# A change to a kernel

A Trainium2 kernel in raw Bass. Each change is traced through the code before it is run; then its result is given, and at the end why.

## The inputs

From the reference program:

~~~python
D_MODEL = 1024
BATCH = 1
SEQ = 256
DEPTH = 2
N_HEADS = 16
HEAD_DIM = D_MODEL // N_HEADS
N_MIXERS = 2
GRID_W = 64
NA_ROWS = 8
NA_COLS = 16
DIL_GROUPS = ((128, 1), (512, 4), (2048, 16))
N_GROUPS = len(DIL_GROUPS)
BAND_BLOCK = 128
D_FF = -(-8 * D_MODEL // (3 * 256)) * 256
RMS_EPS = 1e-6
NEG_INF = -1e30
N_A_LAYERS = (DEPTH + 1) // 2
N_B_LAYERS = DEPTH // 2
DEPTH_2 = 1
CTX_LEN = 256
N_MOD = 6
ADA_SCALE = 0.5
LN_EPS = 1e-5
DN_ALPHA = (2 * DEPTH_2) ** 0.25
DN_BETA = (8 * DEPTH_2) ** -0.25
SSD_HEADS = 8
SSD_HEAD_DIM = 64
SSD_INNER = SSD_HEADS * SSD_HEAD_DIM
SSD_GROUPS = 2
SSD_STATE = 128
SSD_CONV = 3
SSD_CHUNK = 128
SSD_XBC = SSD_INNER + 2 * SSD_GROUPS * SSD_STATE
RWKV_HEADS = 4
RWKV_HEAD_DIM = 64
RWKV_WIDTH = RWKV_HEADS * RWKV_HEAD_DIM
RWKV_DECAY_LORA = 64
RWKV_ICLR_LORA = 64
RWKV_GATE_LORA = 128
RWKV_COLS = 3 * RWKV_WIDTH + 2 * RWKV_DECAY_LORA + 2 * RWKV_ICLR_LORA + RWKV_GATE_LORA
RWKV_LNX_EPS = 64e-5
GLA_HEADS = 4
GLA_KEY_DIM = 32
def setup_inputs(seed=0):
    out = dict(first_inputs(seed))
    for name, value in second_inputs(seed + 1).items():
        if name != "x":
            out[name + "_2"] = value
    return out
def setup_inputs(seed=0):
    import zlib
    import numpy as np
    out = dict(_drawn_inputs(seed))
    spreads = {}
    factors = {'ctx_2': 16.051,
     'c_ctx_2': 5.481,
     'ada_b_2': 2.754,
     'ssd_conv_b_2': 56.67,
     'ssd_dt_bias_2': 37.24,
     'ssd_a_log_2': 30.752,
     'ssd_d_2': 170.854,
     'ssd_norm_w_2': 45.488,
     'rwkv_mu_2': 3.347,
     'rwkv_w0_2': 11.426,
     'rwkv_w2_2': 58.982,
     'rwkv_a0_2': 8.0,
     'rwkv_a2_2': 7.732,
     'rwkv_kk_2': 200.0,
     'rwkv_ka_2': 6.956,
     'rwkv_rk_2': 5.953,
     'rwkv_lnx_w_2': 200.0,
     'rwkv_lnx_b_2': 200.0,
     'gla_gu_2': 17.46,
     'gla_gb_2': 24.003,
     'gla_norm_w_2': 200.0,
     'ln2_b_2': 2.804}
    for name, (base, spread) in spreads.items():
        noise = np.random.default_rng([zlib.crc32(name.encode()), seed]).standard_normal(out[name].shape)
        drawn = base * np.exp(spread * noise) if base else spread * noise
        out[name] = jnp.asarray(drawn.astype(out[name].dtype))
    for name, factor in factors.items():
        out[name] = (out[name] * factor).astype(out[name].dtype)
    return out
~~~

## The kernel

This version passes the check below. Parts that the changes do not touch are left out, as marked.

~~~python
from contextlib import ExitStack
import numpy as np
import concourse.bass as bass
from concourse import mybir
F32 = mybir.dt.float32
F32R = mybir.dt.float32r
I32 = mybir.dt.int32
BF16 = mybir.dt.bfloat16
ALU = mybir.AluOpType
ACT = mybir.ActivationFunctionType
X = mybir.AxisListType.X
P = 128
# ... lines 13 to 16 left out
NT = SEQ // P
# ... lines 18 to 20 left out
HD = 64
# ... lines 22 to 98 left out
SECOND_USE = {
# ... lines 100 to 106 left out
    "spare_rows": ("gl_sums", 2), "mx_up": ("gl_lev", 14), "mx_hid": ("gl_q_n", 14), "mx_silu": ("gl_k_n", 14),
# ... lines 108 to 114 left out
def constants():
# ... lines 116 to 169 left out
    for d in range(2):
        own = [fm[9 * d + 2], fm[9 * d + 1], p == i] + fm[9 * d + 3:9 * d + 9]
        blocks += [m.reshape(P, 2, HD)[np.arange(P), np.arange(P) // HD] for m in own]
    blocks = np.concatenate([m.astype(np.float32) for m in blocks], 1)
    fm = np.concatenate([fm[0], fm[9]], 1).astype(np.float32)
    own = np.arange(SEQ) % 64
    tok = 4 * own + np.arange(SEQ) // 64
# ... lines 177 to 193 left out
def program(nc, d, out, names):
    ctx = ExitStack()
    sems = {}
    def S(name):
        name = SECOND_USE.get(name, (name, 0))[0]
        if name not in sems:
            sems[name] = ctx.enter_context(nc.semaphore(name))
        return sems[name]
    def at(name, n):
        return S(name), SECOND_USE.get(name, (name, 0))[1] + n
# ... lines 204 to 808 left out
    def dil_pe(pe):
# ... lines 810 to 833 left out
        def scores(q):
# ... lines 835 to 843 left out
            for k in range(2):
                for y in range(2):
                    for x in range(2):
                        r, o = slice(HD * x, HD * x + HD), (x + y) % 2
                        own = slice(t * P + HD * o, t * P + HD * o + HD)
                        g = 1 + (k + o) % 2
                        ins = pe.matmul(psum[HD * o:HD * o + HD, 2 * (q % 2) + x, SEQ + HD * k:SEQ + HD * k + HD],
                                        qt[r, g, hp, own], kt[r, g, hp, own], start=True, stop=True)
# ... lines 852 to 1943 left out
    spare = aT.rearrange("p a b -> p (a b)")
    rk_mask = spare[:, 0:1152].rearrange("p (d n i) -> p d n i", d=2, n=9)
    ur = [spare[:, 1152 + 256 * q:1408 + 256 * q] for q in range(2)]
    st = [spare[:, 1664 + 128 * q:1792 + 128 * q].rearrange("p (a i) -> p a i", a=2) for q in range(2)]
    faded = [hid.rearrange("p a b -> p (a b)")[:, 128 * q:128 * q + 128].rearrange("p (a i) -> p a i", a=2) for q in range(2)]
    bon = spare[:, 1920:1928].rearrange("p (t h) -> p t h", t=NT)
# ... lines 1950 to 2419 left out
    def y_lo_pair(k):
        return y_lo[k // 2][:, 2 * (k % 2):2 * (k % 2) + 2, :]
    def out_turn_pe(pe, k, b):
        if k == 2:
            pe.wait_ge(S("o_T"), 2)
        for j, c in enumerate(OUT_PAIRS[k]):
            for t in range(NT):
                ins = pe.transpose(bank(b, P, j * SEQ + t * P), xn[:, t, c * P:(c + 1) * P], ident)
        ins.then_inc(S("o_turned"), 1)
    def out_w_act(act, i, h):
        n, at_h = W_OUT + i, slice(1024 * h, 1024 * h + 1024)
        act.wait_ge(S(f"slot_loaded{n % SLOTS}"), 16 * (n // SLOTS + 1))
        act.activation(out_hi[i][:, 0, at_h], ring[:, n % SLOTS, at_h], ACT.Copy).then_inc(S("w_hi"), 1)
    def out_turned_act(act, k, b):
        c = OUT_PAIRS[k][0]
        act.wait_ge(S("o_turned"), k + 1)
        act.activation(y_hi[:, c:c + 2, :], bank(b).rearrange("p (c s) -> p c s", c=2), ACT.Copy).then_inc(S("o_T"), 1)
        if k == 2:
            act.wait_ge(S("x_split"), X_NO["wo2"] + 1)
        if k < 3:
            act.activation(y_plain[k % 2], bank(b), ACT.Copy).then_inc(S("o_T"), 1)
    def out_early_act(act):
        for h in range(2):
            out_w_act(act, 0, h)
        act.wait_ge(S("rk_T"), 4 * LEVELS)
        beside = iter([(i, h) for i in range(1, 4) for h in range(2)])
        for k in range(7):
            fade_act(act, k)
            if k < 3:
                out_turned_act(act, k, 3 + k % 2)
            for i, h in (next(beside, (4, 0)) for _ in range(1 if k < 3 else 2)):
                if i < 4:
                    out_w_act(act, i, h)
    def out_early_pool(pool):
        def lo(i):
            n = W_OUT + i
            pool.wait_ge(S("w_hi"), W_BASE + 2 * i + 2)
            pool.tensor_tensor(out_lo[i][:, 0, :], ring[:, n % SLOTS, :], out_hi_f[i][:, 0, :], ALU.subtract
                               ).then_inc(S("w_split"), 1)
        lo(0)
        for k in range(3):
            c = OUT_PAIRS[k][0]
            pool.wait_ge(S("o_T"), 2 * k + 2)
            pool.tensor_tensor(y_lo_pair(k), y_plain[k % 2].rearrange("p (c s) -> p c s", c=2), y_hi_f[:, c:c + 2, :],
                               ALU.subtract).then_inc(S("x_split"), 1)
        for i in range(1, 4):
            lo(i)
    def wo_part(pe, i, t, pairs, first, last):
        w = [a[:, 0, :].rearrange("p (c w) -> p c w", c=KC) for a in (out_hi[i], out_lo[i])]
        o, tok = banks(4 + 2 * t, 2)[:, 256 * i:256 * i + 256], slice(t * P, (t + 1) * P)
        for k in pairs:
            for m, c in enumerate(OUT_PAIRS[k]):
                ins = split_product(pe, o, (y_hi[:, c, tok], y_lo_pair(k)[:, m, tok]), [a[:, c, :] for a in w],
                                    first and i % 2 == 0 and (k, m) == (0, 0), last and m == 1, skip_group_check=True)
        return ins
    def wo_pe(pe):
        pe.wait_ge(S("rk_bonus"), 3)
        pe.wait_ge(S("x_split"), X_NO["wo2"] + 3)
        for i in range(4):
            pe.wait_ge(S("w_split"), W_BASE + i + 1)
            wo_part(pe, i, 0, (0, 1, 2), True, False)
        pe.wait_ge(S("rk_kr"), 3)
        out_turn_pe(pe, 3, 1)
        wo_part(pe, 0, 1, (0, 1, 2), True, False)
        pe.wait_ge(S("x_split"), X_NO["wo2"] + 4)
        for i in range(4):
            ins = wo_part(pe, i, 0, (3,), False, True)
        ins.then_inc(S("rows_first"), 1)
        for i in range(1, 4):
            wo_part(pe, i, 1, (0, 1, 2), True, False)
        for i in range(4):
            wo_part(pe, i, 1, (3,), False, True).then_inc(S("item_used"), 1)
    def wo_act(act):
        out_turned_act(act, 3, 1)
        ln_load(act, 0)
        act.dma_start(router_w, d["router_w_2"][0].rearrange("(p c) e -> p c e", p=P)).then_inc(S("router_in"), 16)
    def wo_dve(dve):
        c = OUT_PAIRS[3][0]
        dve.wait_ge(S("o_T"), 7)
        dve.tensor_tensor(y_lo_pair(3), bank(1).rearrange("p (c s) -> p c s", c=2), y_hi_f[:, c:c + 2, :],
                          ALU.subtract).then_inc(S("x_split"), 1)
    MOE = W_OUT + 4
# ... lines 2502 to 2508 stand in the diff
    xr_lo_f, xr_lo = both("xr_lo", top[0] + NT * D, NT * KC, P)
    top[0] += 2 * NT * D
    xg = alloc(2, KC, 2 * P)
    ln_w = [xg.rearrange("p a b c -> p (a b c)")[:, 0:D], aT.rearrange("p a b -> p (a b)")[:, 0:D]]
    ln_b = [xg.rearrange("p a b c -> p (a b c)")[:, D:2 * D], aT.rearrange("p a b -> p (a b)")[:, D:2 * D]]
    one_hot_at = top[0]
    one_hot_f, one_hot = zip(*(both(f"one_hot{q}", one_hot_at + q * 512, NT, 2 * P) for q in range(2)))
    slot_is = [mem[:, one_hot_at + 256 * q:one_hot_at + 256 * (q + 1)].bitcast(BF16).rearrange(
        "p (x t j) -> p x t j", x=2, t=NT) for q in range(2)]
    top[0] = one_hot_at + 1024
    rows_at = [top[0], hid_at, rwkv_bottom, rwkv_bottom + D]
    x_in_rows = [[mem[:, a:a + D] for a in rows_at[2 * q:2 * q + 2]] for q in range(2)]
    top[0] += D
    x_rows = nc.dram_tensor("x_rows", (SEQ, D), F32).ap()
    set_at = (ring_at, MEM - 6 * SLOT)
    assert top[0] <= set_at[1]
    w_up = [[mem[:, a + 2 * SLOT * x:a + 2 * SLOT * (x + 1)].rearrange("p (a c n) -> p a c n", a=2, c=KC)
             for x in range(2)] for a in set_at]
    w_down = [[mem[:, a + SLOT * (4 + x):a + SLOT * (5 + x)].rearrange("p (c n) -> p c n", c=2) for x in range(2)]
              for a in set_at]
    w_rows = [[mem[:, a + SLOT * q:a + SLOT * (q + 1)] for q in range(6)] for a in set_at]
    y = xn
    y_rows = nc.dram_tensor("y_rows", ((EXPERTS + SPARES) * OWN, D), F32).ap()
    taken_at = ([rwkv_bottom + n * D for n in range(4)]
                + [rwkv_bottom + 2 * NT * D + n * D for n in range(2)] + [base_top + 128 + n * D for n in range(2)]
                + [set_at[0] + n * D for n in range(8)])
    taken = [mem[:, a:a + D] for a in taken_at]
    def round_of(r, t):
        return [(7 - 2 * r - m, taken[4 * r + 2 * t + m]) for m in range(2)]
    def taken_done(r, t):
        return f"y_taken{(5 * t, 1, 2, 3 + t)[r]}"
    sil = gain_b[:, 0:256]
    hid_tok = gain_b[:, 256:512]
    hid_T = gain_b[:, 512:768].rearrange("p (c j) -> p c j", c=2)
    top[0] = base_top + (27312 - 25080)
    router_w = vrow[:, 0:KC * EXPERTS].rearrange("p (c e) -> p c e", c=KC)
    scores = alloc(NT, EXPERTS)
    sel = alloc(NT, EXPERTS)
    picked = alloc(NT, EXPERTS)
    g8 = alloc(NT, EGROUPS, 8)
    gr = alloc(NT, 64)
    g_eq = alloc(NT, 64)
    gate = alloc(NT, EXPERTS)
    place = alloc(NT, EXPERTS)
    gateT = alloc(SEQ)
    placeT = alloc(SEQ)
    spare_place = alloc(NT, SPARES)
    spare_gate = alloc(NT, SPARES)
    spare_of = alloc(SPARES)
    spare_less = alloc(SPARES)
    spare_row = alloc(SPARES, dt=I32)
    slot_at = alloc(2 * BATCHES, dt=I32)
    slot_to = alloc(2 * BATCHES, dt=I32)
    slot_none = alloc(2)
    PLAIN = 4
    FILLS = (SPARES + EXPERTS) * OWN // 256
    tok_code = alloc(NT // 2, dt=BF16)
    gs = alloc(NT, EGROUPS)
    g_in = alloc(NT, EGROUPS)
    g_out = alloc(NT, EGROUPS)
    t8 = alloc(NT, 8)
    w_sum = alloc(NT)
    spare_n = alloc(4)
    first_row = gr[:, 1, :]
    out_row = sel
    row8 = alloc(NT, TOP_K)
    row8_at = alloc(NT, TOP_K, dt=I32)
    gate8 = alloc(NT, TOP_K)
    hit = gr[:, 0, :]
    own_row = g_eq[:, 0, :]
    assert top[0] <= base_top + (29360 - 25080), top[0]
    def ln_load(act, k):
        for dst, n in ((ln_w[k], f"ln{k + 1}_w_2"), (ln_b[k], f"ln{k + 1}_b_2")):
            act.dma_start(dst, d[n].to_broadcast([P, D])).then_inc(S("ln_rows"), 16)
    def out_ln_act(act):
        root_table(act)
        for t in range(NT):
            act.wait_ge(S("row_var"), 1 + t)
            act.activation(stat[:, 1, t:t + 1], stat[:, 0, 2 * t + 1:2 * t + 2], ACT.Sqrt, bias=ln_eps
                           ).then_inc(S("row_root"), 1)
# ... lines 2589 to 2672 left out
    def router_dve(dve):
# ... lines 2674 to 2680 left out
        for t in range(NT):
            other, own = bc(gs[:, t, :], 1, 8), bc(gs[:, t, :], 2, 8)
            r3, e3 = (a[:, t, :].rearrange("p (g o) -> p g o", g=8) for a in (gr, g_eq))
            link(dve, "dve", dve.tensor_tensor(r3, other, own, ALU.is_gt))
            link(dve, "dve", dve.tensor_tensor(e3, other, own, ALU.is_equal))
# ... lines 2686 to 2815 left out
        for t in range(NT):
            link(dve, "dve", dve.max(row8[:, t, :], out_row[:, t, :]))
            link(dve, "dve", dve.tensor_tensor(hit, picked[:, t, :], C("rank1"), ALU.mult))
            link(dve, "dve", dve.max(t8[:, t, :], hit))
        link(dve, "dve", dve.scalar_tensor_tensor(t8, t8, float(-KEY), row8, ALU.mult, ALU.add))
        dve.tensor_scalar(row8_at, t8, -1.0, None, ALU.add).then_inc(S("row8_at"), 1)
    def gate_dve(dve, n):
        for t in range(NT):
            link(dve, "dve", dve.scalar_tensor_tensor(hit, out_row[:, t, :], row8[:, t, n:n + 1], gate[:, t, :],
                                                      ALU.is_equal, ALU.mult))
            link(dve, "dve", dve.tensor_reduce(gate8[:, t, n:n + 1], hit, X, ALU.add))
    def pair_cols(k, own, spare):
        kind, n = PAIRS[k]
        return (own if kind == "own" else spare)[:, :, 2 * n:2 * n + 2]
    def expert(w, e):
        return w[0, e].rearrange("(p c) n -> p (c n)", p=P)
    def moe_sp(sp):
        sp.wait_ge(*at("item_used", MOE))
        for q, n in ((0, "sh_w1_2"), (1, "sh_w3_2")):
            sp.dma_start(w_rows[1][q], d[n][0].rearrange("(p c) n -> p (c n)", p=P)).then_inc(S("sh_up_in"), 16)
        sp.dma_start(w_rows[1][4], d["sh_w2_2"][0].rearrange("(p c) n -> p (c n)", p=P)).then_inc(S("sh_down_in"), 16)
        def up_rows(k, n, xs):
            for x in xs:
                for m, w in enumerate(("exp_w1_2", "exp_w3_2")):
                    sp.dma_start(w_rows[k % 2][2 * x + m], expert(d[w], 2 * n + x)).then_inc(S(f"up_in{k % 2}"), 16)
        def down_rows(k, n, xs):
            for x in xs:
                sp.dma_start(w_rows[k % 2][4 + x], expert(d["exp_w2_2"], 2 * n + x)).then_inc(S(f"down_in{k % 2}"), 16)
        for k, (kind, n) in enumerate(PAIRS + [("end", 0)]):
            if k == 1:
                up_rows(k, n, [1])
                down_rows(k, n, [1])
                sp.wait_ge(*at("sh_up", 2))
                up_rows(k, n, [0])
                sp.wait_ge(*at("sh_down", 1))
                down_rows(k, n, [0])
                continue
            if kind == "own":
                if k >= 2:
                    sp.wait_ge(*at("mx_up", k - 1))
                up_rows(k, n, range(2))
            if k == 0:
                down_rows(k, n, range(2))
            elif k >= 3 and PAIRS[k - 1][0] == "own":
                sp.wait_ge(*at("mx_y", k - 2))
                down_rows(k - 1, PAIRS[k - 1][1], range(2))
    def moe_pool(pool):
        def fetch(dst, w, s, done):
            rows = d[w][0].rearrange("e (p c) n -> (e p) (c n)", p=P)
            pool.indirect_dma_start(dst, None, rows, bass.IndirectOffsetOnAxis(ap=spare_row[:, s:s + 1], axis=0),
                                    bounds_check=EXPERTS * P - 1, oob_is_err=False).then_inc(S(done), 16)
        def fetch_up(k, n):
            pool.wait_ge(*at("mx_up", k - 1))
            for x in range(2):
                for m, w in enumerate(("exp_w1_2", "exp_w3_2")):
                    fetch(w_rows[k % 2][2 * x + m], w, 2 * n + x, "spare_up_in")
        def fetch_down(k, n):
            pool.wait_ge(*at("mx_y", k - 1))
            for x in range(2):
                fetch(w_rows[k % 2][4 + x], "exp_w2_2", 2 * n + x, "spare_down_in")
        def rows(b):
            pool.wait_ge(*at("slot_at", b - 1))
            if b > 2:
                pool.wait_ge(*at("x_gathered", 4 * (b - 1)))
            for x in range(2):
                pool.indirect_dma_start(x_in_rows[b % 2][x], None, x_rows, bass.IndirectOffsetOnAxis(
                    ap=slot_at[:, 2 * b + x:2 * b + x + 1], axis=0), bounds_check=SEQ - 1, oob_is_err=False
                    ).then_inc(S(f"x_rows{b % 2}"), 16)
        pool.wait_ge(*at("sh_down", 1))
        for x in range(2):
            ins = pool.memset(x_in_rows[0][x], 0.0)
        link(pool, "pool", ins)
        pool.wait_ge(*at("x_saved", 16))
        pool.wait_ge(*at("spare_rows", 3))
        for k, (kind, n) in enumerate(PAIRS):
            if kind == "spare":
                fetch_up(k, n)
            if k > 2 and PAIRS[k - 1][0] == "spare":
                fetch_down(k - 1, PAIRS[k - 1][1])
            if k and k % 2 == 0 and k // 2 + 1 < BATCHES:
# ... lines 2896 to 2902 stand in the diff
                                bounds_check=(SPARES + EXPERTS) * OWN - 1, oob_is_err=False
                                ).then_inc(S(f"y_put{k % 2}"), 16)
    def after(eng, name, n):
        if n > 0:
            eng.wait_ge(*at(name, n))
    def gather_pe(pe, b, u):
        q = b % 2
        if u == 0 and b < 2:
            pe.wait_ge(*at("one_hot", 2 * b + 2))
        elif u == 0:
            pe.wait_ge(*at(f"x_rows{q}", 32 * (b // 2)))
        n = 4 * b + u
        if n >= 2:
            pe.wait_ge(*at("xg", 2 * (n - 1)))
        if b >= 2:
            for i in range(2):
                for x in range(2):
                    ins = pe.transpose(bank((3, 2)[u % 2], P, 256 * i + P * x),
                                       x_in_rows[q][x].rearrange("p (i c) -> p c i", c=KC)[:, 2 * u + i, :], ident)
            ins.then_inc(S("x_gathered"), 1)
            return
        for i in range(2):
            for t in range(NT):
                for m, rows in enumerate((xr_hi, xr_lo)):
                    ins = pe.matmul(bank((3, 2)[u % 2], 256, 256 * i), rows[:, t * KC + 2 * u + i, :], one_hot[q][:, t, :],
                                    start=t == 0 and m == 0, stop=t == 1 and m == 1)
        ins.then_inc(S("x_gathered"), 1)
    def slot_toks_pe(pe, b):
        pe.wait_ge(*at("one_hot", 2 * b + 2))
        if b > 2:
            pe.wait_ge(*at("slot_at", b - 2))
        for x in range(2):
            for t in range(NT):
                ins = pe.matmul(bank(7, 1, x), slot_is[b % 2][:, x, t, :], tok_code[:, t:t + 1], start=t == 0, stop=t == 1)
        ins.then_inc(S("slot_toks"), 1)
    def slot_at_dve(dve, b):
        dve.wait_ge(*at("slot_toks", b - 1))
        link(dve, "dve", dve.tensor_scalar(slot_none, bank(7, 2), 0.5, 8192.0, ALU.is_lt, ALU.mult))
        for x in range(2):
            kind, n = PAIRS[2 * b + x]
            row = (SPARES // 2 + n if kind == "own" else n) * P
            dve.tensor_scalar(slot_to[:, 2 * b + x:2 * b + x + 1], slot_none[:, x:x + 1], C("tok_code")[:, 0:1],
                              float(row + SEQ), ALU.subtract, ALU.add)
        dve.tensor_scalar(slot_at[:, 2 * b:2 * b + 2], bank(7, 2), -1.0, float(SEQ), ALU.mult, ALU.add
                          ).then_inc(S("slot_at"), 1)
    def loaded(k, name, n):
        if PAIRS[k][0] == "spare":
            return at("spare_" + name, n * (PAIRS[k][1] + 1))
        return at(f"{name}{k % 2}", n * sum(kind == "own" for kind, _ in PAIRS[k % 2:k + 1:2]))
    def moe_pe(pe):
        pe.wait_ge(*at("xr_lo", 1))
        gather_pe(pe, 0, 0)
        spare_end_pe(pe)
        gather_pe(pe, 0, 1)
        gather_pe(pe, 0, 2)
        turn_places_pe(pe)
        gather_pe(pe, 0, 3)
        spares_pe(pe)
        def down(k):
            s = k % 2
            pe.wait_ge(*at("hid_T", k + 1))
            pe.wait_ge(*loaded(k, "down_in", 32))
            after(pe, "y1", k)
            for h in range(2):
                for f in range(2):
                    for e in range(2):
                        r = slice(64 * e, 64 * e + 64)
                        ins = pe.matmul(psum[r, 4 + h, :], hid_T[:, f, r], w_down[s][e][:, f, 512 * h:512 * h + 512],
                                        start=f == 0, stop=f == 1)
            ins.then_inc(S("mx_y"), 1)
        for k in range(len(PAIRS)):
            b, x = divmod(k, 2)
            s = k % 2
            up = (0, 6)[k % 2]
            if k and x == 0 and b + 2 < BATCHES:
                slot_toks_pe(pe, b + 2)
            pe.wait_ge(*loaded(k, "up_in", 64))
            pe.wait_ge(*at("xg", KC * (b + 1)))
            after(pe, "mx_hid", k - 1)
            for c in range(KC):
# ... lines 2983 to 2987 left out
            ins.then_inc(S("mx_up"), 1)
            if b + 1 < BATCHES:
                for u in range(2):
                    gather_pe(pe, b + 1, 2 * x + u)
            if k:
                down(k - 1)
            pe.wait_ge(*at("mx_hid", k + 1))
            if k == 0:
                pe.wait_ge(*at("spare_rows", 3))
            for f in range(2):
                ins = pe.transpose(bank(1, P, f * P), hid_tok[:, f::2], ident)
            ins.then_inc(S("hid_turned"), 1)
            if k == 0:
                slot_toks_pe(pe, 2)
        down(len(PAIRS) - 1)
    def xg_act(act, b, u):
        act.wait_ge(*at("x_gathered", 4 * b + u + 1))
        after(act, "mx_up", 2 * b - 2)
        for i in range(2):
            c = 2 * u + i
            act.activation(xg[:, b % 2, c, :], bank((3, 2)[u % 2], 256, 256 * i), ACT.Identity,
                           scale=modT[:, 4, 0, c:c + 1], bias=modT[:, 3, 0, c:c + 1]).then_inc(S("xg"), 1)
    def y_out(act, k):
        kind, n = PAIRS[k]
        row = (SPARES // 2 + n if kind == "own" else n) * P
        act.wait_ge(*at("y1", k + 1))
        act.dma_start(y_rows[row:row + P, :], y[:, k % 2, :]).then_inc(S(f"y_out{k % 2}"), 16)
    def moe_act(act):
        for u in range(4):
            xg_act(act, 0, u)
        for k in range(len(PAIRS)):
            b, x = divmod(k, 2)
            act.wait_ge(*at("mx_up", k + 1))
            after(act, "mx_hid", k)
            act.activation(sil, bank((0, 6)[k % 2], 256), ACT.Silu).then_inc(S("mx_silu"), 1)
            if b + 1 < BATCHES:
                for u in range(2):
                    xg_act(act, b + 1, 2 * x + u)
            if k == 1:
                act.wait_ge(*at("y_filled", 16 * FILLS))
            if 0 < k <= PLAIN:
                y_out(act, k - 1)
    def one_hot_dve(dve, k):
        b, x = divmod(k, 2)
        if b < 2:
            o = one_hot[b][:, :, x * P:(x + 1) * P].rearrange("p t (e j) -> p t e j", e=2)
        else:
            dve.wait_ge(*at("x_gathered", 4))
            o = slot_is[b % 2][:, x].rearrange("p t (e j) -> p t e j", e=2)
        dve.tensor_tensor(o, bc(bc(C("rank1"), 1, 2), 1, NT), bc(pair_cols(k, place, spare_place), 3, 64), ALU.is_equal
                          ).then_inc(S("one_hot"), 1)
    def y_dve(dve, k):
        dve.wait_ge(*at("mx_y", k + 1))
        if k >= PLAIN + 2:
            dve.wait_ge(S(f"y_put{k % 2}"), 16 * ((k - PLAIN) // 2))
        elif k >= 2:
            dve.wait_ge(*at(f"y_out{k % 2}", 16 * (k // 2)))
        elif k == 0:
            dve.wait_ge(*at("x_saved", 16))
        dve.tensor_tensor(y[:, k % 2, :], banks(4, 2), g2_b, ALU.mult).then_inc(S("y1"), 1)
    def moe_dve(dve):
        dve.tensor_copy(tok_code, C("tok_code"))
        for k in range(2, 6):
            one_hot_dve(dve, k)
        for k in range(len(PAIRS)):
            b, x = divmod(k, 2)
            dve.wait_ge(*at("mx_silu", k + 1))
            after(dve, "hid_turned", k)
            dve.tensor_tensor(hid_tok, sil, bank((0, 6)[k % 2], 256, 256), ALU.mult).then_inc(S("mx_hid"), 1)
            if k:
                y_dve(dve, k - 1)
            dve.wait_ge(*at("hid_turned", k + 1))
            after(dve, "mx_y", k)
            dve.tensor_copy(hid_T, bank(1, 256).rearrange("p (c j) -> p c j", c=2)).then_inc(S("hid_T"), 1)
            if k == 0:
                slot_at_dve(dve, 2)
            elif x and b + 3 < BATCHES:
                slot_at_dve(dve, b + 3)
            if x == 0 and b + 3 < BATCHES:
                for n in range(2):
                    one_hot_dve(dve, 2 * b + 6 + n)
            if k == 1:
# ... lines 3070 to 3077 stand in the diff
            add_taken(dve, 3, t)
            for h in range(2):
                link(dve, "dve", dve.bn_stats(stat[:, 2, 12 * t + 6 * h:12 * t + 6 * h + 6],
                                              x_tok[:, t, 512 * h:512 * h + 512]))
            dve.bn_aggr(stat[:, 0, 2 * t:2 * t + 2], stat[:, 2, 12 * t:12 * t + 12]).then_inc(S("row_var"), 1)
# ... lines 3083 to 3101 stand in the diff
                for n, dst in round_of(r, t):
                    pool.indirect_dma_start(dst, None, y_rows[0:rows, :],
                                            bass.IndirectOffsetOnAxis(ap=row8_at[:, t, n:n + 1], axis=0),
                                            bounds_check=rows - 1, oob_is_err=False
                                            ).then_inc(S(taken_done(r, t)), 16)
    def add_taken(dve, r, t):
        if t == 0 or r in (0, 3):
            dve.wait_ge(*at(taken_done(r, t), 16 * (2 if r in (0, 3) else 4)))
        for n, y_t in round_of(r, t):
            link(dve, "dve", dve.scalar_tensor_tensor(x_tok[:, t, :], y_t, gate8[:, t, n:n + 1], x_tok[:, t, :], ALU.mult,
                                                      ALU.add))
    def block2_sp(sp):
        mix_in_sp(sp)
        for e in range(FILLS):
            sp.dma_start(y_rows[256 * e:256 * e + 256, :], d["exp_w1_2"][0, e].rearrange("(r a) n -> r (a n)", a=4)
                         ).then_inc(S("y_filled"), 16)
        for i in range(4):
            load(sp, d["w_out_2"][0].rearrange("(c p) n -> p c n", p=P)[:, :, 256 * i:256 * i + 256], KC, 256)
        moe_sp(sp)
    def block2_pe(pe):
        ctx_turn_pe(pe)
        rms_turn_pe(pe, 0)
        pe.wait_ge(S("norm_T"), KC * 6)
        mixed_pe(pe)
        ssd_pe(pe)
        rwkv_prep_pe(pe)
        rwkv_a_pe(pe)
        rwkv_levels_pe(pe)
        rwkv_scan_pe(pe)
        wo_pe(pe)
        rms_turn_pe(pe, ROUTER_BANK)
        router_pe(pe)
        shared_pe(pe)
        rank_pe(pe)
        shared_down_pe(pe)
        moe_pe(pe)
    def block2_act(act):
        ctx_out_act(act)
        x_root_act(act)
        norm_n["act"] += 1
        for c in range(0, KC, 2):
            x_out(act, c)
        mixed_act(act)
        ssd_act(act)
        rwkv_prep_act(act)
        rwkv_a_act(act)
        rwkv_levels_act(act)
        out_early_act(act)
        rwkv_end_act(act)
        wo_act(act)
        out_ln_act(act)
        rows_hi_act(act)
        router_act(act)
        shared_act(act)
        act.wait_ge(*at("sh_hid", 1))
        ln_load(act, 1)
        moe_act(act)
        last_ln_act(act)
    def block2_dve(dve):
        x_rows_dve(dve)
        for c in range(1, KC, 2):
            x_out(dve, c)
        mixed_dve(dve)
        ssd_dve(dve)
        rwkv_prep_dve(dve)
        rwkv_a_dve(dve)
        rwkv_levels_dve(dve)
        rwkv_scan_dve(dve)
        rwkv_end_dve(dve)
        wo_dve(dve)
        out_ln_dve(dve, g1_b)
        rows_lo_dve(dve)
        router_dve(dve)
        shared_dve(dve)
        rank_dve(dve)
        moe_dve(dve)
        last_ln_dve(dve)
    def block2_pool(pool):
        mixed_pool(pool)
        rwkv_prep_pool(pool)
# ... lines 3182 to 3228 left out
    at = (RPB_C * (5 - half) + NA_COLS - 1 - c)[:, None, None, None] + RPB_R * RPB_C * np.arange(HEADS)[:, None, None]
    at = at + RPB_C * np.arange(6)[:, None] + np.arange(GRID_W)
# ... lines 3231 to 3260 left out
~~~

## The check

Each version is built for the chip and then run in the instruction-level simulator with its race detector on. The run must end, and the outputs must be finite and agree with the reference within bounds. A version can fail by a data race, a semaphore race, a deadlock, NaN or inf, wrong values, a read of memory that it has not written, or a refusal by the build. The simulator fills memory that was never written with NaN and refuses most reads of bytes that still belong to an earlier tile. The race detector takes semaphore waits and drains, with what follows from them, as order. Queue order serves between TensorE's matmuls and transposes, except in the row-tile case below; on another engine it does not order a compute instruction's write after an earlier compute instruction's read, whatever the distance. It also counts as data races, when nothing orders them, two engines on one PSUM bank and 32-partition quadrant, reads included; two matmuls from different row tiles of one tiling mode into one bank and quadrant; and two Pool instructions in which different Q7 cores both read or both write the same 16 partitions, the cores being counted from each operand's start partition. A wait on an engine's compute instruction covers its earlier compute instructions. Most reads of SBUF or PSUM bytes last written under another tensor's name are refused, padding included.

## Change 1, to the kernel above

~~~diff
--- before.py
+++ after.py
@@ -2502,7 +2502,7 @@
     PAIRS = []
     for n in range(14):
         PAIRS += [("own", 2 * n), ("own", 2 * n + 1), ("spare", n)]
-    PAIRS += [("own", 28), ("spare", 14), ("own", 29), ("spare", 15), ("own", 30), ("own", 31)]
+    PAIRS += [("own", 28), ("spare", 14), ("spare", 15), ("own", 29), ("own", 30), ("own", 31)]
     BATCHES = len(PAIRS) // 2
     top[0] = rwkv_bottom
     xr_hi_f, xr_hi = both("xr_hi", top[0], NT * KC, P)
@@ -2896,7 +2896,6 @@
                 rows(k // 2 + 1)
             if k - 3 >= PLAIN:
                 y_put(pool, k - 3)
-        y_put(pool, len(PAIRS) - 3)
     def y_put(pool, k):
         pool.wait_ge(*at("y1", k + 1))
         pool.indirect_dma_start(y_rows, bass.IndirectOffsetOnAxis(ap=slot_to[:, k:k + 1], axis=0), y[:, k % 2, :], None,
@@ -3070,8 +3069,10 @@
                 picks_dve(dve)
             elif 2 <= k < 2 + TOP_K:
                 gate_dve(dve, k - 2)
+        for t in range(NT):
+            add_taken(dve, 0, t)
         y_dve(dve, len(PAIRS) - 1)
-        for r in range(3):
+        for r in range(1, 3):
             for t in range(NT):
                 add_taken(dve, r, t)
         for t in range(NT):
@@ -3083,19 +3084,21 @@
     def take_pool(pool):
         pool.wait_ge(*at("row8_at", 1))
         pool.wait_ge(*at("x_gathered", 4 * BATCHES))
-        pool.wait_ge(*at("mx_up", 46))
         for r in range(4):
             if r == 0:
                 for q in range(2):
                     pool.wait_ge(*at(f"y_out{q}", 16 * 2))
-                    pool.wait_ge(S(f"y_put{q}"), 16 * 21)
+                    pool.wait_ge(S(f"y_put{q}"), 16 * (21 - q))
             elif r == 1:
+                y_put(pool, len(PAIRS) - 3)
+                pool.wait_ge(S("y_put1"), 16 * 21)
+                pool.wait_ge(*at("mx_up", 46))
+            elif r == 2:
                 y_put(pool, len(PAIRS) - 2)
-            elif r == 2:
-                y_put(pool, len(PAIRS) - 1)
                 pool.wait_ge(S("y_put0"), 16 * 22)
                 pool.wait_ge(*at("mx_y", 47))
             elif r == 3:
+                y_put(pool, len(PAIRS) - 1)
                 pool.wait_ge(S("y_put1"), 16 * 22)
             rows = (SPARES + EXPERTS - (4, 4, 2, 0)[r]) * OWN
             for t in range(NT):
~~~

### Trace

**Step 1. The hunks.**
- Hunk 1 reorders the tail of `PAIRS`. k=44 becomes ("spare", 15) and k=45 becomes ("own", 29). Every loop over `PAIRS` is touched: weight sets `w_rows[k % 2]`, the semaphores `spare_up_in`, `spare_down_in`, `up_in*`, `down_in*`, and the rows in `slot_to`.
- Hunk 2 drops `y_put(pool, len(PAIRS) - 3)`, that is k=45, from the end of `moe_pool`.
- Hunk 3 moves `add_taken(dve, 0, t)` ahead of `y_dve(dve, 47)`.
- Hunk 4 reworks `take_pool`. Round 0 waits `y_put1` at 16*20. Puts 45, 46 and 47 move to rounds 1, 2 and 3. The `mx_up` 46 wait moves to round 1.

**Step 2. Positions.** The loop gives 14*3 = 42 entries, k=0..41, with spares at k=2, 5, ..., 41. The tail is now k=42 own 28, 43 spare 14, 44 spare 15, 45 own 29, 46 own 30, 47 own 31. There are 48 entries, so `BATCHES` = 24, as before. What is new is two spares at adjacent positions. The old tail had them at 43 and 45, and the loop has them three apart.

**Step 3. Do adjacent spares still load safely into the weight sets?** k=43 uses set 1 and k=44 uses set 0, so the buffers differ. `fetch_up(k)` waits `mx_up` at k-1: for 44 that is 43, so position 42, the previous user of set 0, has finished its up matmuls. `fetch_down(44)` waits `mx_y` 43, which is down(42). The bytes are free in both cases.

**Step 4. Does the spare semaphore still name one load per wait?** All spare up loads increment one semaphore: `fetch(w_rows[k % 2][2 * x + m], w, 2 * n + x, "spare_up_in")`, four DMAs of 16, so 64 for each pair. The PE waits through `loaded`: `return at("spare_" + name, n * (PAIRS[k][1] + 1))`, with n=64.
- First trip, k=2: the wait is for 64. The next spare fetch, k=5, waits `mx_up` 4, so position 3 is done and the k=2 wait has passed.
- Middle trip, k=20 (n=6): the wait is for 448. The next fetch, k=23, waits `mx_up` 22, so position 21 is done.
- Old tail: k=43 waits for 960. The fetch for k=45 waits `mx_up` 44, and the 44th increment comes from position 43 itself, after its wait. That was ordered by one position exactly.
- New tail: k=43 still waits for 64*15 = 960. The fetch for k=44 waits `mx_up` 43, which position 42 gives.

So at the PE's wait for 960, eight DMAs can be in flight on `spare_up_in`: four of spare 14 and four of spare 15.

**Step 5. Does anything on Pool hold the second fetch until the first has landed?** After `fetch_up(43, 14)`, the k=43 trip tests `PAIRS[42]`, which is own, so there is no fetch_down. 43 is odd, so there is no `rows`. Then `y_put(pool, 40)` waits `y1` 41. That comes from y_dve(40), which runs in DVE's trip 41 on PE work of positions 40 and 41. Trip k=44 opens with `fetch_up(44, 15)`, waiting `mx_up` 43. None of these lines depends on `spare_up_in` reaching 960. The PE reaches its k=43 wait only after `mx_up` 43, the same event that releases the second fetch.

Program order on Pool is no substitute. The Trainium skill's DMA page says that DMAs spread over 16 engines finishing independently, and that with two in flight on one semaphore an early count of the later one can fill the wait for the earlier. It asks for one semaphore per in-flight slot. The wait for 960 can therefore be met by 16 of spare 15's increments while spare 14's last weights are still landing in set 1.

**Step 6. The down side.** `fetch_down(43, 14)` issues in trip 44 after `mx_y` 42. `fetch_down(44, 15)` issues in trip 45 after `mx_y` 43, which is down(42). The PE's down(43) waits `spare_down_in` 32*15 = 480 and follows down(42) in the queue. Again nothing orders the second fetch after that wait.

**Step 7. The own loads.** own 29 at k=45 loads through `up_in1` after `mx_up` 44, and position 43 of that set has finished. Its down load waits `mx_y` 44. The counts are sums by parity taken from `PAIRS`, so they follow the reorder. This is consistent.

**Step 8. Puts and deadlock.** Puts of odd k run 5, 7, ..., so 20 end at k=43 and 21 at k=45. Round 0 waits 336 on `y_put0` (through 44) and 320 on `y_put1` (through 43). Put 45 needs `y1` 46, which DVE's trip 46 gives. y_dve(47) waits `y_put1` 336, supplied in round 1. The earlier add_taken(0) needs only round 0's gathers, which need nothing after y1 45. Puts 46 and 47 wait `y1` 47 and 48, both reachable. No cycle.

**Step 9. Destinations without `mx_up` 46.** Round 0 writes `taken[0..3]`, four rows of D from `rwkv_bottom`, over `xr_hi`, `xr_lo` and `x_in_rows[1]`. `x_gathered` 96 closes the reads of these. `taken[4]` and `taken[5]` lie at `rwkv_bottom + 2 * NT * D`, the even half of `xg`, whose last reader is position 45. Round 1 keeps the 46 wait for it.

**Step 10. Round 0's source range.** `rows` still uses 4 for r=0, so the view is y_rows[0:5888]. own 29 sits at rows (16+29)*128 = 5760..5887, and put 45 is now issued after round 0's gathers with no wait on them. Sorted picks n=7 and n=6 have at least six larger experts, so they should not select own 29. If the detector takes the whole declared source, this is a write-after-read race. Whether it does is not shown by the printed lines, so it stays a possible second fault.

**Step 11. Weighing.** The count on `spare_up_in` becomes ambiguous at k=43, before any of `take_pool` runs, and the printed waits leave no order to save it. The range overlap of step 10 is later and less certain. A deadlock is not expected. The forecast is a semaphore race at the PE's wait for spare 14's weights.

Verdict before the run: it fails with a semaphore race (chance of passing: 10 in 100).

### Result

The version failed with a semaphore race.

~~~text
SemaphoreRace: PE (I-10805) waits for semaphore $221 spare_up_in >= 960, which can be met by Pool (I-16825) (incremented it to 912), Pool (I-16828) (incremented it to 928), Pool (I-16831) (incremented it to 944), Pool (I-16834) (incremented it to 960) and also by Pool (I-16842) (incremented it to 976), Pool (I-16845) (incremented it to 992), Pool (I-16848) (incremented it to 1008), Pool (I-16851) (incremented it to 1024): on hardware the wait may pass after either.
~~~

## Trying a fix

Steps 4 and 5 found it: `spare_up_in >= 960` belongs to spare 14, and spare 15's fetch supplies 976 to 1024. Step 6's `spare_down_in` gets the same order. Each fetch must follow its predecessor's landing. Step 10's range must also exclude own 29: 6, not 4.

~~~diff
--- before.py
+++ after.py
@@ -2866,4 +2866,5 @@
                                     bounds_check=EXPERTS * P - 1, oob_is_err=False).then_inc(S(done), 16)
         def fetch_up(k, n):
+            after(pool, "spare_up_in", 64 * n)
             pool.wait_ge(*at("mx_up", k - 1))
             for x in range(2):
@@ -2871,4 +2872,5 @@
                     fetch(w_rows[k % 2][2 * x + m], w, 2 * n + x, "spare_up_in")
         def fetch_down(k, n):
+            after(pool, "spare_down_in", 32 * n)
             pool.wait_ge(*at("mx_y", k - 1))
             for x in range(2):
@@ -3101,5 +3103,5 @@
                 y_put(pool, len(PAIRS) - 1)
                 pool.wait_ge(S("y_put1"), 16 * 22)
-            rows = (SPARES + EXPERTS - (4, 4, 2, 0)[r]) * OWN
+            rows = (SPARES + EXPERTS - (6, 4, 2, 0)[r]) * OWN
             for t in range(NT):
                 for n, dst in round_of(r, t):
~~~

Pool now waits for 960 and 480 before it issues spare 15's up and down loads, so their increments follow those that the PE counts. The awaited loads are already issued, so no cycle arises. Round 0 ends at row 5760, which keeps put 45 outside its source; picks 7 and 6 each have six larger entries. The main remaining risk is a hidden destination overlap in round 0, issued earlier than before. Chance of passing: 80 in 100.

The patched version passed the check.

The run confirms that the two Pool waits cure the race; it was not run on a chip. They give up the overlap of spare 15's up loads with spare 14's up loads, and of its down loads with spare 14's down loads. "Each fetch must follow its predecessor's landing" is too strong: order after the PE's wait also serves. "Step 10's range must also exclude own 29" is unproven: step 10 left open whether the detector takes the whole declared source.

## Why change 1 failed

On `spare_up_in`, an increment that the PE's wait does not count must be ordered after that wait, or after the increments that it counts. Before the change, `pool.wait_ge(*at("mx_up", k - 1))` gave the first order, since spares stood at least two positions apart: the fetch for k=45 waited for `mx_up` 44, from position 43 itself. The patched waits on Pool give the second.

A chip could be harmed too. The Trainium skill's DMA page says that with two DMAs in flight on one semaphore a wait can pass before the first has landed, so the matmuls could read stale weights (not run).

The trace in hindsight. Steps 4 and 5 decided it, and they hold. Step 6's second semaphore, `spare_down_in` at 480, was not reported; the patched version orders it as well. On step 10's doubt: the first run stopped at the semaphore race, and the patched version ends round 0's source range at row 5760, below own 29. Step 10's argument from sorted picks leans on left-out lines that form `out_row`.

To carry over. When a schedule list is reordered and its loads share one counting semaphore, recheck for each two successive loads on that semaphore that the later load is ordered after the consumer's wait on the earlier load, or after the earlier load's landing, and not merely after the buffer is free.
